# A change to a kernel

A Trainium2 kernel in Tile for eight cores. Each change is traced through the code before it is run; then its result is given, and at the end why.

## The inputs

From the reference program:

~~~python
D_MODEL = 1024
BATCH = 1
SEQ = 1024
DEPTH = 2
N_Q_A = 8
N_KV_A = 2
HEAD_DIM_A = 64
W_A = N_Q_A * HEAD_DIM_A
W_KV_A = N_KV_A * HEAD_DIM_A
WINDOW = 128
BLOCK = 128
N_HEADS_B = 4
HEAD_DIM_B = 128
W_B = N_HEADS_B * HEAD_DIM_B
N_HEADS_C = 4
DK_C = 128
DV_C = 256
WK_C = N_HEADS_C * DK_C
WV_C = N_HEADS_C * DV_C
GATE_RANK = 16
GATE_TEMP = 16.0
N_MEM = 256
N_HEADS_M = 4
HEAD_DIM_M = 128
W_M = N_HEADS_M * HEAD_DIM_M
CHUNK = 16
EPS = 1e-6
MASK_VALUE = -1e30
MIN_GATE = 1e-30
N_EVEN = (DEPTH + 1) // 2
N_ODD = DEPTH // 2
EVEN_SIZES = (W_A, W_KV_A, W_KV_A, W_A, W_B, W_B, W_B, W_B, W_B, W_M, W_M)
ODD_SIZES = (WK_C, WK_C, WV_C, WV_C, GATE_RANK, GATE_RANK, W_M, W_M)
EVEN_IN = sum(EVEN_SIZES)
ODD_IN = sum(ODD_SIZES)
MIX_EVEN = W_A + W_B + W_M
MIX_ODD = WV_C + W_M
kernel_name = "hybrid_bidir_swa_hgrn2_gla_mem"
_drawn_inputs = setup_float32
def setup_float32(seed: int = 0) -> dict:
    key = jax.random.key(0)
    ks = jax.random.split(key, 18)
    nrm = lambda k, shape, scale: jax.random.normal(k, shape, jnp.float32) * scale
    return {
        "x": nrm(ks[0], (BATCH, SEQ, D_MODEL), 1.0),
        "mem": nrm(ks[1], (BATCH, N_MEM, D_MODEL), 1.0),
        "norm_even": 1.0 + nrm(ks[2], (N_EVEN, D_MODEL), 0.02),
        "w_in_even": nrm(ks[3], (N_EVEN, D_MODEL, EVEN_IN), D_MODEL ** -0.5),
        "sink": nrm(ks[4], (N_EVEN, N_Q_A), 0.5),
        "lb_param": nrm(ks[5], (N_EVEN, 2, W_B), 0.5),
        "hgrn_norm": 1.0 + nrm(ks[6], (N_EVEN, W_B), 0.02),
        "w_out_even": nrm(ks[7], (N_EVEN, MIX_EVEN, D_MODEL), MIX_EVEN ** -0.5),
        "norm_odd": 1.0 + nrm(ks[8], (N_ODD, D_MODEL), 0.02),
        "w_in_odd": nrm(ks[9], (N_ODD, D_MODEL, ODD_IN), D_MODEL ** -0.5),
        "w_gate_up": nrm(ks[10], (N_ODD, 2, GATE_RANK, WK_C), GATE_RANK ** -0.5),
        "b_gate": nrm(ks[11], (N_ODD, 2, WK_C), 0.1),
        "gla_norm": 1.0 + nrm(ks[12], (N_ODD, WV_C), 0.02),
        "w_out_odd": nrm(ks[13], (N_ODD, MIX_ODD, D_MODEL), MIX_ODD ** -0.5),
        "mem_norm": 1.0 + nrm(ks[14], (D_MODEL,), 0.02),
        "w_mem_kv": nrm(ks[15], (DEPTH, D_MODEL, 2 * W_M), D_MODEL ** -0.5),
        "final_norm": 1.0 + nrm(ks[16], (D_MODEL,), 0.02),
    }
def setup_float32(seed=0):
    import zlib
    import numpy as np
    out = dict(_drawn_inputs(seed))
    spreads = {}
    factors = {'norm_even': 4.539,
     'sink': 8.0,
     'hgrn_norm': 6.768,
     'norm_odd': 3.461,
     'b_gate': 3.184,
     'gla_norm': 6.894,
     'mem_norm': 8.0,
     'final_norm': 2.858}
    for name, (base, spread) in spreads.items():
        noise = np.random.default_rng([zlib.crc32(name.encode()), seed]).standard_normal(out[name].shape)
        drawn = base * np.exp(spread * noise) if base else spread * noise
        out[name] = __import__('jax').numpy.asarray(drawn.astype(out[name].dtype))
    for name, factor in factors.items():
        out[name] = (out[name] * factor).astype(out[name].dtype)
    return out
def setup_inputs():
    return {k: jnp.asarray(v).astype(jnp.bfloat16) for k, v in setup_float32(0).items()}
~~~

## The kernel

This version passes the check below. Parts that the changes do not touch are left out, as marked.

~~~python
import numpy as np
from concourse import mybir, bass
from concourse.libnrt import (
    TRN2_NUM_CORES_PER_NODE,
    PhysicalAddress,
    get_dma_mask_from_physical,
    logical_to_physical_core_id,
)
from concourse.kernels.custom_comms.operand import DstId, remote_transfer
from concourse.kernels.custom_comms.mesh import tile_mesh_allgather_device
BF = mybir.dt.bfloat16
F32 = mybir.dt.float32
AF = mybir.ActivationFunctionType
ALU = mybir.AluOpType
AX = mybir.AxisListType
G8 = [list(range(8))]
NODE = TRN2_NUM_CORES_PER_NODE
NEG = -1e30
def input_shard_spec():
    return {}
def _phys(node_id_4):
    return [logical_to_physical_core_id(lg, node_id_4, trn_type="TRN2") for lg in range(NODE)]
# ... lines 23 to 43 left out
class Group:
    def __init__(self, tc, outs, n):
        self.tc, self.outs, self.n = tc, outs, n
        self.cm = tc.collective(replica_groups=G8, shared_outs=outs, sems=n + 1)
        self.cc = self.cm.__enter__()
        self.passed = self.cc.remote_sem_update_broadcast(self.cc.sems[n]).ins
    def send(self, i, targets, src_of, dst_of, engines=16, ns=None, wait=True):
        cc, tc = self.cc, self.tc
        same = _writes(0, targets, engines) == _writes(1, targets, engines)
        for arm in tc.SwitchCoreId([mybir.EngineType.Pool], n=NODE if same else 4 * NODE):
            rank, ws = _writes(arm.node_id_4 & 1, targets, engines)[arm.pa.phys]
            tr = []
            for t, pd, m in ws:
                pa = PhysicalAddress.from_phys(pd)
                tr.append(remote_transfer(
                    dst_ids=[DstId(rid=pa.rid, pnc=pa.pnc)], dma_engine_mask=m,
                    remote_sem=cc.sems[i].sem, src=src_of(rank, t), dst=dst_of(rank, t)))
            cc.remote_dma_fused(tr)
        if wait:
            self.wait(i, engines, ns)
    def wait(self, i, engines, ns=None):
        self.cc.wait_inc(self.cc.sems[i], engines, acquire=[self.outs[i]], expected_ns=ns)
# ... lines 66 to 84 left out
    def close(self, ns=None):
        self.cc.wait_inc(self.cc.sems[self.n], self.passed.remote_sem_inc(), acquire=[self.outs[-1]], expected_ns=ns)
        self.cm.__exit__(None, None, None)
def p2p(tc, outs, targets, src_of, dst_of, engines=16, ns=None):
    g = Group(tc, outs, 1)
    g.send(0, targets, src_of, dst_of, engines, ns)
    g.close()
def _half(r):
    return [r - r % 4 + j for j in range(4)]
def _masks():
    s = np.arange(32)[:, None]
    t = np.arange(32)[None, :]
    out = []
    for l in range(5):
        par = (s >> (l + 1)) == (t >> (l + 1))
        sb, tb = (s >> l) & 1, (t >> l) & 1
        out.append(par & (sb == 0) & (tb == 1))
        out.append(par & (sb == 1) & (tb == 0))
    out += [s == t, np.zeros((32, 32), bool)]
    m = np.stack(out, 1).astype(np.float32)
    return np.tile(m, (4, 1, 1)).reshape(128, 12 * 32)
def kernel(tc, ins, outs):
# ... lines 107 to 111 left out
    DBG = globals().get("DBG")
    def dbg(name, ap):
        if DBG is not None:
            d = nc.dram_tensor("dbg_" + name, list(ap.shape), ap.dtype)
            nc.sync.dma_start(out=d.ap() if hasattr(d, "ap") and callable(d.ap) else d[:], in_=ap)
# ... lines 117 to 133 left out
    with tc.sbuf_pool(name="sb", bufs=1) as sb, tc.sbuf_pool(name="wk", bufs=2) as wk, \
            tc.psum_pool(name="ps", bufs=1) as pp:
        nct = [0]
        def T(shape, dt=BF, pool=sb, **k):
            nct[0] += 1
            return pool.tile(shape, dt, name=f"t{nct[0]}", **k)
        def big():
            return pp.tile([128, 512], F32, name="psbig", tag="big", bufs=4)
        def trp():
            return pp.tile([128, 8, 128], BF, name="pstr", tag="tr", bufs=2)
        dma = nc.sync.dma_start
        mm = nc.tensor.matmul
        V = nc.vector
        ACT = nc.scalar.activation
        P = nc.gpsimd
# ... lines 149 to 161 left out
        def wload(dst, src, off, n):
            dma(out=dst, in_=src[:, bass.ds(off, n)].rearrange("(k p) n -> p k n", p=128))
# ... lines 164 to 207 left out
        wZ1 = T([128, 8, 416], BF, sb, tag="wZ")
# ... lines 209 to 230 left out
        def warm(n, cols=512):
            p = big()
            for _ in range(n):
                mm(p[:, 0:cols], lhsT=zt[:, 0:128], rhs=zt[:, 0:cols], start=True, stop=True)
        maskt = cb[:, 512:896].rearrange("p (l t) -> p l t", t=32)
        def rstd(ms, n, rmul=None):
            r = T([128, n], F32)
            v = T([128, n], F32)
            P.tensor_scalar(v[:], ms, 1e-6, None, op0=ALU.add)
            P.tensor_tensor(r[:], v[:], mhalf[:, 0:n], op=ALU.pow)
            if rmul is not None:
                V.tensor_tensor(r[:], r[:], rmul, op=ALU.mult)
            return r
# ... lines 244 to 249 left out
        ET = mybir.EngineType
        man0 = tc.manual_schedule(engines={ET.PE, ET.DVE, ET.Activation, ET.Pool})
        man0.__enter__()
        warm(12)
        pt = big()
        mm(pt[:, 0:18], lhsT=nrm[:], rhs=ident[0:18, 0:18], start=True, stop=True)
        V.tensor_copy(gcol[:], pt[:, 0:18])
        V.tensor_scalar(negb[:, 0:2], gcol[:, 16:18], -1.0, None, op0=ALU.mult)
        V.tensor_scalar(negb[:, 2:4], gcol[:, 16:18], 1.0 / 16, None, op0=ALU.mult)
        def hilo_t(src):
            p = trp()
            for k in range(8):
                nc.tensor.transpose(p[:, k, :], src[:, k * 128:(k + 1) * 128], ident)
            return p
        def act_pr(p, go):
            pr = T([128, 8, 128], F32, wk, tag="pr")
            for k in range(8):
                ACT(pr[:, k], p[:, k], AF.Copy, scale=gcol[:, go + k:go + k + 1])
            return pr
        def hilo(p, go, hi, lo):
            pr = act_pr(p, go)
            ACT(hi, pr[:], AF.Copy)
            return lambda: P.tensor_tensor(lo, pr[:], hi, op=ALU.subtract)
        def sumsq(src, dst):
            junk = T([128, 1024], BF, wk, tag="junk", bufs=1)
            ACT(junk[:], src, AF.Square, scale=1.0 / 32, accum_out=dst)
        def xstat_a(b0, b1):
            V.tensor_scalar(vx[:, b0:b1], ssx[:, b0:b1], 1e-6, None, op0=ALU.add)
            P.tensor_tensor(rx[:, b0:b1], vx[:, b0:b1], mhalf[:, b0:b1], op=ALU.pow)
        def xstat_b(b0, b1):
            for b in range(b0, b1):
                V.tensor_scalar(diag[:, b], ident, rx[:, b:b + 1], None, op0=ALU.mult)
        g8 = gcol[:, 0:8].unsqueeze(2).to_broadcast([128, 8, 128])
        xps = []
        for b in range(4):
            p = trp() if b < 2 else pp.tile([128, 8, 128], BF, name="pstr2", tag="lv", bufs=2)
# ... lines 286 to 294 left out
        def lo_of(b, pr):
            bl = slice(b * 128, (b + 1) * 128)
            P.tensor_tensor(xL[:, :, bl], pr[:], xT[:, :, bl], op=ALU.subtract)
        def v_lo(b):
            pr = T([128, 8, 128], F32, wk, tag="pr")
            V.tensor_tensor(pr[:], xps[b][:], g8, op=ALU.mult)
            lo_of(b, pr)
# ... lines 302 to 304 left out
        def proj_g(pairs, m, n=512, every=2048):
            p = big()
            nl = len(pairs)
            c = 0
            for i, (w, rhs) in enumerate(pairs):
                for k in range(8):
                    mm(p[0:m, 0:n], lhsT=w(k), rhs=rhs(k), start=(i == 0 and k == 0), stop=(i == nl - 1 and k == 7))
                    c += n
                    if c >= every and not (i == nl - 1 and k == 7):
                        c = 0
                        yield
            return p
        def now(gen):
            while True:
                try:
                    next(gen)
                except StopIteration as e:
                    return e.value
        def proj(w, m, rhs, n=512):
            return now(proj_g([(w, rhs)], m, n))
        def rowbc(b0, n, rB):
            p = big()
            mm(p[:, 0:n * 128], lhsT=onesf[:], rhs=diag[:, b0:b0 + n].rearrange("p b t -> p (b t)"), start=True, stop=True)
            ACT(rB, p[:, 0:n * 128], AF.Copy)
        rB = T([128, 640], F32, sb, tag="rB")
        rh = T([128, 5], F32)
        def split(p, n, mul, rb, hi, lo):
            f = T([128, 512], F32, wk, tag="spl")
            V.scalar_tensor_tensor(f[:, 0:n], p[:, 0:n], mul, rb, op0=ALU.mult, op1=ALU.mult)
            ACT(hi, f[:, 0:n], AF.Copy)
            P.tensor_tensor(lo, f[:, 0:n], hi, op=ALU.subtract)
        class Filler:
            def __init__(self, fns):
                def chain():
                    for f in fns:
                        yield from f()
                        yield
                self.it = chain()
            def step(self, n):
                for _ in range(n):
                    if next(self.it, self) is self:
                        return
        class Scan:
            def __init__(self, qraw, Qs, Ks, fs, ksum, dv):
                self.qraw, self.Qs, self.Ks, self.tots, self.ksum, self.dv = qraw, Qs, Ks, fs, ksum, dv
                self.msk = T([128, 11, 4, 32], BF, wk, tag="msk", bufs=1)
                self.lv = {}
                self.pend = None
                self.split, self.kpool, self.late = False, False, []
                self.W = T([128, 2, 16], F32, wk, tag="Wend", bufs=1)
            def small(self, slot, K, Q):
                t = slot // 4
                if t not in self.lv:
                    self.lv[t] = pp.tile([128, 4, 4, 32], F32, name="lv", tag="lv", bufs=2)
                for c in range(4):
                    for b in range(4):
                        o = c * 128 + b * 32
                        mm(self.lv[t][32 * b:32 * b + 32, slot % 4, c, :], lhsT=K[:, o:o + 32], rhs=Q[:, o:o + 32], start=True, stop=True)
                if slot % 4 == 3 or slot == 10:
                    self.pend = (t, 4 if t < 2 else 3)
            def masks(self):
                if self.pend is not None:
                    t, n = self.pend
                    self.pend = None
                    src, eng = self.lv[t], V
                    if self.split and t < 2:
                        src, eng = T([128, 4, 4, 32], BF, wk, tag=f"PTa{t}", bufs=1), P
                        ACT(src[:], self.lv[t][:], AF.Copy)
                    go = lambda: eng.tensor_tensor(self.msk[:, 4 * t:4 * t + n], src[:, 0:n],
                                                   maskt[:, 4 * t:4 * t + n, :].unsqueeze(2).to_broadcast([128, n, 4, 32]), op=ALU.mult)
                    if self.split and t < 2:
                        self.late.append(go)
                    else:
                        go()
            def level(self, l, d):
# ... lines 380 to 382 left out
                if l < 5:
                    self.small(2 * l + d, K, Q)
                    if l == 4 and d == 1:
                        self.small(10, self.ksum, self.qraw)
                elif l < 7:
                    if l == 5 and d == 0:
                        self.abig = pp.tile([128, 4, 128], F32, name="abig", tag="lv", bufs=2)
# ... lines 390 to 396 left out
                if l == 7:
                    if d == 0:
                        self.p7 = big()
                    for j in range(2):
                        se, te = (2 * j, 2 * j + 1) if d == 0 else (2 * j + 1, 2 * j)
                        mm(self.p7[:, (2 * d + j) * 128:(2 * d + j + 1) * 128], lhsT=K[:, se * 128:se * 128 + 128],
                           rhs=Q[:, te * 128:te * 128 + 128], start=True, stop=True)
                if l == 7 and d == 1:
                    self.A7 = T([128, 4, 128], BF, wk, tag="A7", bufs=1)
                    ACT(self.A7[:].rearrange("p a b -> p (a b)"), self.p7[:], AF.Copy)
                tv = t[:].rearrange("p (n two) -> p n two", two=2)
                nt = T([128, n2], F32, wk, tag=f"tot{l}_{d}", bufs=1)
# ... lines 409 to 415 left out
            def end_state(self, Vv):
                dv, Ks, tots, W = self.dv, self.Ks, self.tots, self.W
                n = tots[0].shape[1]
                V.tensor_copy(W[:, 0, n - 1:n], tabt[:, 4:5])
                V.tensor_copy(W[:, 1, 0:1], tabt[:, 5:6])
                for j in range(n - 2, -1, -1) if n <= 4 else ():
                    V.tensor_tensor(W[:, 0, j:j + 1], W[:, 0, j + 1:j + 2], tots[0][:, j + 1:j + 2], op=ALU.mult)
                if n > 4:
                    V.tensor_tensor_scan(W[:, 0, n - 2::-1], tots[0][:, n - 1:0:-1], onesf[:, 0:n - 1], tabt[:, 4:5], ALU.mult, ALU.mult)
                V.tensor_tensor_scan(W[:, 1, 1:n], tots[1][:, 0:n - 1], onesf[:, 0:n - 1], tabt[:, 5:6], ALU.mult, ALU.mult)
                Kc = [T([128, 512], BF, wk, tag=f"Kc{d}", bufs=1) for d in range(2)]
                for d in range(2):
                    (P if d and self.kpool else V).tensor_tensor(Kc[d][:].rearrange("p (n s) -> p n s", n=n), Ks[d][:].rearrange("p (n s) -> p n s", n=n),
                                    W[:, d, 0:n].unsqueeze(2).to_broadcast([128, n, 512 // n]), op=ALU.mult)
                yield
                ptr = big()
                for d in range(2):
                    for c in range(4):
                        mm(ptr[:, c * 128:(c + 1) * 128], lhsT=Kc[d][:, c * 128:(c + 1) * 128], rhs=ident, start=(d == 0 and c == 0), stop=(d == 1 and c == 3))
                KT = T([128, 4, 128], BF, wk, tag="KT", bufs=1)
                ACT(KT[:].rearrange("p a b -> p (a b)"), ptr[:], AF.Copy)
                yield
                u = big()
                for c in range(4):
                    mm(u[:, 0:dv], lhsT=KT[:, c, :], rhs=Vv[:, c, :], start=(c == 0), stop=(c == 3))
                snd = T([128, dv], BF, sb, tag="snd")
                ACT(snd[:], u[:, 0:dv], AF.Copy)
                if not hasattr(self, "R"):
                    self.open_remote()
                self.grp.send(0, lambda r: [r ^ 4], lambda r, t: snd[:], lambda r, t: self.R[:], 8, 3000)
                self.grp.close()
            def open_remote(self):
                self.R = T([128, self.dv], BF, sb, tag="R")
                self.grp = Group(tc, [self.R[:]], 1)
            def finish_levels(self):
                Ks, Qs, tots = self.Ks, self.Qs, self.tots
                self.p8 = [big(), big()]
                for d in range(2):
                    for j in range(2):
                        s0, t0 = (j, 256) if d == 0 else (2 + j, 0)
                        mm(self.p8[d][:, j * 256:(j + 1) * 256], lhsT=Ks[d][:, s0 * 128:s0 * 128 + 128], rhs=Qs[d][:, t0:t0 + 256], start=True, stop=True)
                ab = T([128, 2], F32, wk, tag="ab")
                V.tensor_tensor(ab[:, 0:1], tots[0][:, 0:1], tabt[:, 6:7], op=ALU.mult)
                V.tensor_tensor(ab[:, 1:2], tots[1][:, 1:2], tabt[:, 7:8], op=ALU.mult)
                Qc = self.Qc = [T([128, 512], BF, wk, tag=f"Qc{d}", bufs=1) for d in range(2)]
                A7 = self.A7
                A8 = T([128, 8, 128], BF, wk, tag="A8", bufs=1)
                ACT(A8[:, 0:4].rearrange("p a b -> p (a b)"), self.p8[0][:], AF.Copy)
                V.tensor_copy(A8[:, 4:8].rearrange("p a b -> p (a b)"), self.p8[1][:])
                for d, sl, sc in ((0, slice(0, 256), tabt[:, 5:6]), (0, slice(256, 512), ab[:, 0:1]),
                                  (1, slice(0, 256), ab[:, 1:2]), (1, slice(256, 512), tabt[:, 4:5])):
                    V.tensor_scalar(Qc[d][:, sl], Qs[d][:, sl], sc, None, op0=ALU.mult)
                self.off = {(0, 1): A7[:, 0], (2, 3): A7[:, 1], (1, 0): A7[:, 2], (3, 2): A7[:, 3],
                            (0, 2): A8[:, 0], (0, 3): A8[:, 1], (1, 2): A8[:, 2], (1, 3): A8[:, 3],
                            (2, 0): A8[:, 4], (2, 1): A8[:, 5], (3, 0): A8[:, 6], (3, 1): A8[:, 7]}
            def assemble(self):
                abig, msk = self.abig, self.msk
                for sl in range(11):
                    for b in range(4):
                        mm(abig[32 * b:32 * b + 32, :, 32 * b:32 * b + 32], lhsT=ident[:, 32 * b:32 * b + 32],
                           rhs=msk[:, sl], start=(sl == 0), stop=(sl == 10))
                self.A = T([128, 4, 128], BF, wk, tag="Acomb", bufs=1)
                ACT(self.A[:], abig[:], AF.Copy)
            def out_local(self, Vv, nears=(True, False), chunks=(0, 1, 2, 3)):
                dv, per = self.dv, 512 // self.dv
                if nears[0]:
                    self.pt = [big() for _ in range(4 // per)]
                self.po = [self.pt[c // per][:, (c % per) * dv:(c % per + 1) * dv] for c in range(4)]
                for near in nears:
                    for c in chunks:
                        for s in range(4):
                            if (s // 2 == c // 2) == near:
                                mm(self.po[c], lhsT=self.A[:, c, :] if s == c else self.off[(s, c)], rhs=Vv[:, s, :],
                                   start=(near and s % 2 == 0 and c % per == 0), stop=False)
            def out_remote(self, gate_of, mix_of, rscale):
                self.out_remote_mm()
                self.out_remote_norm(gate_of, mix_of, rscale)
            def out_remote_mm(self, chunks=(0, 1, 2, 3)):
                per = 512 // self.dv
                for c in chunks:
                    for d in range(2):
                        mm(self.po[c], lhsT=self.Qc[d][:, c * 128:(c + 1) * 128], rhs=self.R[:], start=False, stop=(d == 1 and c % per == per - 1))
            def out_remote_norm(self, gate_of, mix_of, rscale):
                dv = self.dv
                ss = T([128, 4], F32, wk, tag="ss4")
                for c in range(4):
                    junk = T([128, dv], BF, wk, tag="junk2")
                    ACT(junk[:], self.po[c], AF.Square, scale=dv ** -0.5, accum_out=ss[:, c:c + 1])
                for c0 in (0, 2):
                    r = rstd(ss[:, c0:c0 + 2], 2, None if rscale is None else rscale[:, c0:c0 + 2])
                    for c in (c0, c0 + 1):
                        V.scalar_tensor_tensor(mix_of(c), self.po[c], r[:, c - c0:c - c0 + 1], gate_of(c), op0=ALU.mult, op1=ALU.mult)
        def pv(PTs, Vs, n, gate, mix):
            p = big()
            ni = len(PTs)
            pvw = p[:, 0:ni * n].rearrange("p (i d) -> p i d", i=ni)
            for i in range(ni):
                for j in range(len(PTs[i])):
                    mm(pvw[:, i], lhsT=PTs[i][j], rhs=Vs[i][j], start=(j == 0), stop=(j == len(PTs[i]) - 1))
            yield
            V.tensor_tensor(mix, p[:, 0:ni * n].rearrange("p (i d) -> p i d", i=4), gate, op=ALU.mult)
        class MemAttn:
            SC = 128.0 ** -0.5
            def __init__(self, qs, l):
                self.qs, self.l, self.vm = qs, l, Vm[l]
                self.den = T([128, 4], F32, wk, tag="denm")
                self.PT = [None] * 4
                self.gd = T([128, 4, 128], F32, wk, tag="gdm", bufs=1)
            def scores(self, i2):
                p = big()
                pairs = [(0, 0)] if len(self.qs) == 1 else [(0, 0), (0, 1), (1, 0)]
                for i in range(2):
                    q0 = (i2 * 2 + i) * 128
                    for n, (a, c) in enumerate(pairs):
                        mm(p[:, i * 256:(i + 1) * 256], lhsT=self.qs[a][:, q0:q0 + 128], rhs=KmT[self.l][c][:], start=(n == 0), stop=(n == len(pairs) - 1))
                yield
                mx = T([128, 2], F32, wk, tag="mxm")
                V.reduce_max(mx[:], p[:].rearrange("p (i k) -> p i k", i=2), axis=AX.X)
                nm = T([128, 2], F32, wk, tag="nmm")
                V.tensor_scalar(nm[:], mx[:], -self.SC, None, op0=ALU.mult)
                yield
                Pm = T([128, 2, 256], BF, wk, tag="Pm")
                for i in range(2):
                    ACT(Pm[:, i], p[:, i * 256:(i + 1) * 256], AF.Exp, scale=self.SC, bias=nm[:, i:i + 1], accum_out=self.den[:, i2 * 2 + i:i2 * 2 + i + 1])
                yield
                t = trp()
                for i in range(2):
                    for mb in range(2):
                        nc.tensor.transpose(t[:, i * 2 + mb, :], Pm[:, i, mb * 128:(mb + 1) * 128], ident)
                PT = T([128, 4, 128], BF, wk, tag="PTm")
                ACT(PT[:], t[:, 0:4], AF.Copy)
                for i in range(2):
                    self.PT[i2 * 2 + i] = [PT[:, i * 2], PT[:, i * 2 + 1]]
            def prep(self, rscale, gate):
                rr = T([128, 4], F32, wk, tag="rr")
                V.reciprocal(rr[:], self.den[:])
                if rscale is not None:
                    V.tensor_tensor(rr[:], rr[:], rscale, op=ALU.mult)
                V.tensor_tensor(self.gd[:], gate, rr[:].unsqueeze(2).to_broadcast([128, 4, 128]), op=ALU.mult)
            def finish(self, mix):
                yield from pv(self.PT, [[self.vm[:, 0], self.vm[:, 1]]] * 4, 128, self.gd[:], mix)
        xr = lambda k: xT[:, k, 0:512]
        xl = lambda k: xL[:, k, 0:512]
        fpair = T([128, 2, 512], F32, sb, tag="fp")
        fs = [fpair[:, 0], fpair[:, 1]]
        zp = [big(), big()]
        def zmm(d, h):
            sl = slice(h * 256, (h + 1) * 256)
            for k in range(8):
                mm(zp[d][:, sl], lhsT=wZ[:, k, d * 128:(d + 1) * 128], rhs=xT[:, k, sl], start=(k == 0), stop=(k == 7))
# ... lines 566 to 581 left out
        for d in range(2):
            V.tensor_scalar(fs[d], fs[d], 1e-30, None, op0=ALU.max)
        pqb = proj(lambda k: wZ[:, k, 256:384], 128, xr)
        haloT = hilo_t(xb[:, 4])
        qs_ = T([128, 512], F32, wk, tag="spl")
# ... lines 587 to 592 left out
        for d in range(2):
            Q = T([128, 512], BF, sb, tag=f"Q{d}")
# ... lines 595 to 606 left out
        qAh, qAl = bun[:, 1536:2048], bun[:, 2048:2560]
        qMh, qMl = T([128, 512], BF, sb, tag="qM"), bun[:, 2560:3072]
        mT, mL = T([128, 8, 256]), T([128, 8, 256], BF, sb, tag="mL")
        rm = T([128, 2], F32)
# ... lines 611 to 615 left out
        def f_iB():
            for i2 in range(2):
                p = big()
                for i in (2 * i2, 2 * i2 + 1):
                    for k in range(8):
                        mm(p[:, (i % 2) * 128:(i % 2) * 128 + 128], lhsT=xT[:, k, i * 128:(i + 1) * 128], rhs=wV[:, k, 64:192], start=(k == 0), stop=(k == 7))
                yield
                for i in (2 * i2, 2 * i2 + 1):
                    ACT(V0[:, i], p[:, (i % 2) * 128:(i % 2) * 128 + 128], AF.Copy, scale=rh[:, i:i + 1])
        def f_halo_stat():
            xstat_b(4, 5)
            rowbc(4, 1, rB[:, 512:640])
            yield
        def f_bias():
            for e in range(2):
                b = T([128, 384])
                V.tensor_scalar(b[:], cb[:, 128:512], tabt[:, e:e + 1], None, op0=ALU.mult)
                ed = T([128, 2, 128])
                V.tensor_scalar(ed[:, 0], b[:, 0:128], tabt[:, 2:3], None, op0=ALU.add)
                V.tensor_scalar(ed[:, 1], b[:, 256:384], tabt[:, 3:4], None, op0=ALU.add)
                biasv.append((b, ed))
            V.tensor_copy(sk[:], sinkb[:])
            yield
        def two(c0):
            w = lambda k: wQ[:, k, c0:c0 + 128]
            return [(w, xr), (w, xl)]
        def f_qA():
            p = yield from proj_g(two(0), 128, 512, 1024)
            split(p, 512, 0.125, rB[:, 0:512], qAh, qAl)
        def f_kA():
            p = yield from proj_g(two(128), 128, 512, 1024)
            split(p, 512, 1.0, rB[:, 0:512], kAh[:, 128:640], kAl[:, 128:640])
        def f_kAh():
            w = lambda k: wQ[:, k, 128:256]
            p = yield from proj_g([(w, lambda k: xT[:, k, 512:640]), (w, lambda k: xL[:, k, 512:640])], 128, 128)
            split(p, 128, 1.0, rB[:, 512:640], kAh[:, 0:128], kAl[:, 0:128])
            P.tensor_copy(kAh[:, 640:768], kAh[:, 0:128])
            P.tensor_copy(kAl[:, 640:768], kAl[:, 0:128])
        def f_vA():
            p = big()
            for i in range(5):
                for k in range(8):
                    mm(p[:, i * 64:(i + 1) * 64], lhsT=xT[:, k, i * 128:(i + 1) * 128], rhs=wV[:, k, 0:64], start=(k == 0), stop=(k == 7))
                if i == 2:
                    yield
            yield
            for i in range(4):
                ACT(Va[:, i + 1], p[:, i * 64:(i + 1) * 64], AF.Copy, scale=rx[:, i:i + 1])
            ACT(Va[:, 0], p[:, 256:320], AF.Copy, scale=rx[:, 4:5])
            ACT(Va[:, 5], p[:, 256:320], AF.Copy, scale=rx[:, 4:5])
        def f_qM():
            p = yield from proj_g(two(256), 128)
            yield
            split(p, 512, 1.0, rB[:, 0:512], qMh[:], qMl)
        ssm = T([128, 2], F32)
        mlo = [None] * 2
        def mem_block(b):
            mlo[b] = hilo(hilo_t(memx[:, b]), 8, mT[:, :, b * 128:(b + 1) * 128], mL[:, :, b * 128:(b + 1) * 128])
        dgm = T([128, 2, 128], F32)
        def mem_stat_a():
            for b in range(2):
                sumsq(memx[:, b], ssm[:, b:b + 1])
        def mem_stat_p():
            v = T([128, 2], F32)
            P.tensor_scalar(v[:], ssm[:], 1e-6, None, op0=ALU.add)
            P.tensor_tensor(rm[:], v[:], mhalf[:, 0:2], op=ALU.pow)
        def mem_stat():
            for b in range(2):
                V.tensor_scalar(dgm[:, b], ident, rm[:, b:b + 1], None, op0=ALU.mult)
        def mem_bc():
            rmB = env["rmB"] = T([128, 256], F32)
            p = big()
            mm(p[:, 0:256], lhsT=onesf[:], rhs=dgm[:].rearrange("p b t -> p (b t)"), start=True, stop=True)
            ACT(rmB[:], p[:, 0:256], AF.Copy)
        def f_km(l):
            w = lambda k: wkm[:, k, l, :]
            mr, ml = lambda k: mT[:, k, :], lambda k: mL[:, k, :]
            p = yield from proj_g([(w, mr), (w, ml)] if l == 0 else [(w, mr)], 128, 256)
            kh = T([128, 256])
            if l == 0:
                kl = T([128, 256])
                split(p, 256, 1.0, env["rmB"][:], kh[:], kl[:])
                KmT.append([kh, kl])
            else:
                V.tensor_tensor(kh[:], p[:, 0:256], env["rmB"][:], op=ALU.mult)
                KmT.append([kh])
        def f_vm(l):
            p = big()
            for mb in range(2):
                for k in range(8):
                    mm(p[:, mb * 128:mb * 128 + 128], lhsT=mT[:, k, mb * 128:(mb + 1) * 128], rhs=wvm[:, k, l, :], start=(k == 0), stop=(k == 7))
            yield
            for mb in range(2):
                ACT(Vm[l][:, mb], p[:, mb * 128:mb * 128 + 128], AF.Copy, scale=rm[:, mb:mb + 1])
        def gate_into(dst, p, scale):
            tg = T([128, 384], F32, wk, tag="tg")
            ACT(tg[:], p[:, 0:384], AF.Tanh, scale=scale)
            V.scalar_tensor_tensor(dst, tg[:], 1.0, p[:, 0:384], op0=ALU.add, op1=ALU.mult)
        def f_gate0(i):
            p = big()
            for k in range(8):
                mm(p[:, 0:384], lhsT=xT[:, k, i * 128:(i + 1) * 128], rhs=wG[:, k, :], start=(k == 0), stop=(k == 7))
                if k == 4:
                    yield
            yield
            gate_into(gate0[:, i], p, rh[:, i:i + 1])
        def f_gB():
            P.tensor_tensor(gB[:], gate0[:, :, 128:256], hgb[:].unsqueeze(1).to_broadcast([128, 4, 128]), op=ALU.mult)
            yield
# ... lines 725 to 727 left out
        PTA = [None] * 4
        def f_attn(i):
# ... lines 730 to 765 left out
            PT = T([128, 6, 128], BF, wk, tag=f"PTa{i}", bufs=1)
            ACT(PT[:], t[:, 0:6], AF.Copy)
            PTA[i] = PT
        def f_attn_out():
# ... lines 770 to 783 left out
        sumsq(xb[:, 4], ssx[:, 4:5])
        ACT(wQ[:, :, 192:256], wQ[:, :, 128:192], AF.Copy)
        now(f_iB())
        warm(3)
        fm = Filler([f_qA, f_kA])
        es = Filler([lambda: S0.end_state(V0)])
        for slot in range(16):
            S0.masks()
            S0.level(slot // 2, slot % 2)
            if slot in (9, 12):
                es.step(1)
            if slot < 15:
                fm.step(2 if slot in (10, 13) else 1)
            if slot == 5:
                mem_stat_a()
            if slot == 7:
                xstat_a(4, 5)
            if slot == 12:
                xstat_b(4, 5)
                mem_stat()
            if slot == 8:
                mem_stat_p()
            if slot == 10:
                for go in S0.late:
                    go()
            if slot == 11:
                mem_block(0)
            if slot == 13:
                halo_lo()
            if slot == 14:
                S0.assemble()
        S0.finish_levels()
        rowbc(4, 1, rB[:, 512:640])
        fm.step(99)
        mem_bc()
        now(f_bias())
        now(f_kAh())
        now(f_vA())
        mlo[0]()
        wout1 = []
        def wout1_load(j, tg, after=None):
            w = T([128, 4, 1024], BF, sb, tag=tg)
            if after is not None:
                V.tensor_copy(w[0:1, 0, 0:1], after)
            dma(out=w[:], in_=ins["w_out_odd"][0, j * 512:(j + 1) * 512, :].rearrange("(k p) n -> p k n", p=128))
            wout1.append(w)
        wout1_load(0, "xb")
        wout1_load(1, "xL")
        class Exchange:
            def __init__(self, w, ktile, pieces):
                self.w, self.ktile, self.pieces, self.ps = w, ktile, pieces, None
                self.recv = [T([128, 4, len(qs) * 128], BF, sb, tag=f"recv{len(qs)}") for qs in pieces]
                self.grp = Group(tc, [t[:] for t in self.recv], len(pieces))
            def send(self, j, mix, ns, between=None):
                qs = self.pieces[j]
                nq = len(qs)
                recv = self.recv[j]
                snd = T([128, 4, nq * 128], BF, sb, tag=f"send{nq}")
                for h in range(2):
                    if between is not None and h:
                        between()
                    p = trp()
                    for i in (2 * h, 2 * h + 1):
                        for n, q in enumerate(qs):
                            nc.tensor.transpose(p[:, (i % 2) * nq + n, :], mix[:, i, q * 128:(q + 1) * 128], ident)
                    pw = p[:, 0:2 * nq].rearrange("p (i n) t -> p i (n t)", n=nq)
                    if h == 0:
                        ACT(snd[:, 0:2], pw, AF.Copy)
                    else:
                        V.tensor_copy(snd[:, 2:4], pw)
                self.go(j, snd, ns)
            def go(self, j, snd, ns):
                recv = self.recv[j]
                self.grp.send(j, _half, lambda r, t: snd[:, t % 4], lambda r, t: recv[:, r % 4], ns=ns)
            def project(self, j, last, ns=(0, 1)):
                recv, qs = self.recv[j], self.pieces[j]
                if self.ps is None:
                    self.ps = [pp.tile([128, 512], F32, name="pso", tag="lv", bufs=2) for _ in range(2)]
                for n in ns:
                    for c, (a, q) in enumerate(enumerate(qs)):
                        for r in range(4):
                            lm = mm(self.ps[n][:], lhsT=recv[:, r, a * 128:(a + 1) * 128], rhs=self.w(self.ktile(q, r))[:, n * 512:(n + 1) * 512],
                               start=(j == 0 and c == 0 and r == 0), stop=(last and c == len(qs) - 1 and r == 3))
                return lm
        def residual_norm(ps, mul, resid, xnew, gb, dst):
# ... lines 869 to 879 left out
            P.tensor_tensor(v[:], v[:], mhalf[:, 0:1], op=ALU.pow)
            ACT(dst[:, 0], xg[:], AF.Copy, scale=v[:, 0:1])
            V.scalar_tensor_tensor(dst[:, 1], xnew[:, sls[1]], v[:, 0:1], gb[:, sls[1]], op0=ALU.mult, op1=ALU.mult)
        A = [f_attn(i) for i in range(4)]
        gq = f_qM()
        M0[0] = MemAttn([qMh, qMl], 0)
        M0s = [M0[0].scores(i) for i in range(2)]
        def drain(g):
            for _ in g:
                pass
        def loc():
            S0.out_local(V0)
            S0.out_remote_mm()
        fo = f_attn_out()
        X = [[lambda: mem_block(1), lambda: mlo[1](), lambda: drain(gq)],
             [lambda: drain(f_gate0(0)), lambda: drain(f_km(0)), lambda: es.step(99)],
             [lambda: drain(f_gate0(1)), lambda: next(M0s[0]), lambda: drain(f_gate0(2)), lambda: next(M0s[0]), lambda: next(M0s[0])],
             [lambda: next(M0s[1]), lambda: next(M0s[1]), lambda: drain(f_gate0(3)), lambda: drain(f_gB()), lambda: next(fo),
              lambda: next(M0s[1]), loc]]
        for i in range(4):
            if i == 3:
                E0 = Exchange(lambda kt: wout0[:, kt], lambda q, r: q * 4 + r, [(0, 1), (2,)])
            next(A[i])
            next(A[i])
            for f in X[i]:
                f()
            if i < 3:
                drain(A[i])
        M0[0].prep(rx[:, 0:4], gate0[:, :, 256:384])
        S0.out_remote_norm(lambda c: gB[:, c], lambda c: mix0[:, c, 128:256], rx[:, 0:4])
        drain(A[3])
        now(f_vm(0))
        drain(M0s[0])
        next(fo)
        drain(M0s[1])
        drain(fo)
        mo = M0[0].finish(mix0[:, :, 256:384])
        next(mo)
        E0.send(0, mix0, 3000)
        drain(mo)
        now(f_km(1))
        E0.send(1, mix0, 3000)
        now(f_vm(1))
        E0.grp.close()
        E0.project(0, False)
        E0_last = E0.project(1, True)
        man0.__exit__(None, None, None)
        x2 = T([128, 1024], F32, sb, tag="mL")
# ... lines 928 to 935 left out
        for h in range(2):
# ... lines 937 to 939 left out
            if h == 0:
                V.tensor_copy(hSa[:], p[:, 0:4])
                G1.send(0, _half, lambda r, t: hSa[:], lambda r, t: hTa[:, r % 4], ns=4000)
            else:
                act_last = ACT(hSb[:, 0:4], p[:, 0:4], AF.Copy)
        p = big()
        for k in range(8):
            rt_last = mm(p[0:32, 0:128], lhsT=wZ1[:, k, 256:288], rhs=hSa[:, k] if k < 4 else hSb[:, k - 4], start=(k == 0), stop=(k == 7))
        V.tensor_copy(hSb[0:32, 4], p[0:32, 0:128])
        with tc.issue_after(act_last.ins):
            nc.scalar.preload_act_table_set("natural_log_exp_and_others")
        G1.send(1, _half, lambda r, t: hSb[:], lambda r, t: hTb[:, r % 4], ns=4000)
        G1.close()
        with tc.issue_after(rt_last.ins):
            warm(5)
        hr = lambda k: hTa[:, :, k, :] if k < 4 else hTb[:, :, k - 4, :]
        hk = lambda i, k: hTa[:, i, k, :] if k < 4 else hTb[:, i, k - 4, :]
        allo = T([128, 8, 1024], BF, sb, tag="wout")
        V.tensor_copy(allo[0:1, 0, 0:1], hTa[0:1, 0, 0, 0:1])
        wout1_load(2, "wo1c", hTa[0:1, 0, 0, 0:1])
        dma(out=allo[:].rearrange("p r f -> p (r f)"), in_=x[0].rearrange("(p a) d -> p (a d)", p=128))
        ET = mybir.EngineType
        man = tc.manual_schedule(engines={ET.PE, ET.DVE, ET.Activation, ET.Pool})
        man.__enter__()
        f2 = T([128, 2, 512], F32, sb, tag="fp")
        fs = [f2[:, d] for d in range(2)]
        ab = T([128, 2, 512], F32, wk, tag="pr")
        mn = T([128, 512], F32, wk, tag="spl")
        pk, pq = big(), big()
        pus = [pp.tile([128, 512], F32, name="pus", tag="lv", bufs=2) for _ in range(2)]
        def qk(h):
            for p, c0 in ((pk, 0), (pq, 128)):
                for k in range(4 * h, 4 * h + 4):
                    mm(p[:], lhsT=wZ1[:, k, c0:c0 + 128], rhs=hr(k), start=(k == 0), stop=(k == 7))
        qk(0)
        for d in range(2):
            mm(pus[d][:], lhsT=wup[:, d * 128:(d + 1) * 128], rhs=hTb[0:32, :, 4, :], start=True, stop=True)
        qk(1)
        qraw = T([128, 512], BF, sb, tag="qraw")
        ksum = T([128, 512], BF, sb, tag="ksum")
        Ks = [T([128, 512], BF, sb, tag=f"kk{d}") for d in range(2)]
        Qs = [T([128, 512], BF, sb, tag=f"Q{d}") for d in range(2)]
        ACT(ab[:, 0], pus[0][:], AF.Abs, bias=gcol[:, 16:17])
        V.tensor_scalar(mn[:], pus[1][:], negb[:, 1:2], None, op0=ALU.min)
        V.scalar_tensor_tensor(ab[:, 1], mn[:], 2.0, pus[1][:], op0=ALU.mult, op1=ALU.subtract)
        for d in range(2):
            ACT(ab[:, d], ab[:, d], AF.Exp, scale=-1.0 if d == 0 else 1.0, bias=0.0 if d == 0 else gcol[:, 17:18])
            ACT(ab[:, d], ab[:, d], AF.Ln, bias=1.0)
        V.scalar_tensor_tensor(ab[:, 0], pus[0][:], negb[:, 0:1], ab[:, 0], op0=ALU.min, op1=ALU.subtract)
        V.tensor_copy(Ks[0][:], pk[:])
        V.tensor_tensor(ab[:, 1], mn[:], ab[:, 1], op=ALU.subtract)
        for d in range(2):
            ACT(fs[d], ab[:, d], AF.Exp, scale=1.0 / 16.0, bias=negb[:, 2 + d:3 + d])
            V.scalar_tensor_tensor(Qs[d][:], pq[:], 128.0 ** -0.5, fs[d], op0=ALU.mult, op1=ALU.mult)
        ACT(Ks[1][:], pk[:], AF.Copy)
        ACT(ksum[:], pk[:], AF.Copy, scale=2.0)
        ACT(qraw[:], pq[:], AF.Copy, scale=128.0 ** -0.5)
        S1 = Scan(qraw, Qs, Ks, fs, ksum, 256)
        S1.split = S1.kpool = True
        V1 = T([128, 4, 256], BF, sb, tag="gdA")
        gate1 = T([128, 4, 256], BF, sb, tag="gate")
        gC = T([128, 4, 256], BF, sb, tag="rB")
        mix1 = T([128, 4, 256], BF, sb, tag="mix")
        qM1 = T([128, 512], BF, sb, tag="qM")
        def g_v(i2):
            p = big()
            for i in (2 * i2, 2 * i2 + 1):
                for k in range(8):
                    mm(p[:, (i % 2) * 256:(i % 2) * 256 + 256], lhsT=hk(i, k), rhs=wV1[:, k, :], start=(k == 0), stop=(k == 7))
                    if k == 3:
                        yield
                if i % 2 == 0:
                    yield
            ACT(V1[:, 2 * i2:2 * i2 + 2].rearrange("p i d -> p (i d)"), p[:], AF.Copy)
        def g_q():
            p = big()
            for k in range(8):
                mm(p[:], lhsT=wZ1[:, k, 288:416], rhs=hr(k), start=(k == 0), stop=(k == 7))
                if k % 2 and k < 7:
                    yield
            ACT(qM1[:], p[:], AF.Copy)
        def g_gate(i2):
            p = big()
            for i in (2 * i2, 2 * i2 + 1):
                for k in range(8):
                    mm(p[:, (i % 2) * 256:(i % 2) * 256 + 256], lhsT=hk(i, k), rhs=wG1[:, k, 0:256], start=(k == 0), stop=(k == 7))
                    if k == 3:
                        yield
                if i % 2 == 0:
                    yield
            ACT(gate1[:, 2 * i2:2 * i2 + 2].rearrange("p i d -> p (i d)"), p[:], AF.Silu)
            for i in (2 * i2, 2 * i2 + 1) if i2 else ():
                P.tensor_tensor(gC[:, i], gate1[:, i], glb[:], op=ALU.mult)
        SC = 128.0 ** -0.5
        denm = T([128, 4], F32, wk, tag="denm")
        rrm = T([128, 4], F32, wk, tag="rr")
        PTm = [None] * 2
        gMT = T([128, 512], F32, wk, tag="gdm", bufs=1)
        msnd = T([128, 4, 128], BF, sb, tag="send1")
        class Mem:
            def __init__(self):
                self.p, self.P, self.Pn, self.nm = [None] * 2, [None] * 2, [None] * 2, [None] * 2
            def scores(self, i2):
                p = self.p[i2] = big()
                for i in range(2):
                    q0 = (i2 * 2 + i) * 128
                    mm(p[:, i * 256:(i + 1) * 256], lhsT=qM1[:, q0:q0 + 128], rhs=KmT[1][0][:], start=True, stop=True)
            def softmax_v(self, i2):
                p = self.p[i2]
                mx = T([128, 2], F32, wk, tag="mxm")
                V.reduce_max(mx[:], p[:].rearrange("p (i k) -> p i k", i=2), axis=AX.X)
                nm = self.nm[i2] = T([128, 2], F32, wk, tag="nmm")
                V.tensor_scalar(nm[:], mx[:], -SC, None, op0=ALU.mult)
            def softmax_a(self, i2):
                p, nm = self.p[i2], self.nm[i2]
                Pm = self.P[i2] = T([128, 2, 256], F32, wk, tag="spl")
                for i in range(2):
                    ACT(Pm[:, i], p[:, i * 256:(i + 1) * 256], AF.Exp, scale=SC, bias=nm[:, i:i + 1], accum_out=denm[:, i2 * 2 + i:i2 * 2 + i + 1])
            def normalise(self, i2):
                sl = slice(2 * i2, 2 * i2 + 2)
                V.reciprocal(rrm[:, sl], denm[:, sl])
                Pn = self.Pn[i2] = T([128, 2, 256], BF, wk, tag="Pm")
                for i in range(2):
                    V.tensor_scalar(Pn[:, i], self.P[i2][:, i], rrm[:, 2 * i2 + i:2 * i2 + i + 1], 0.5, op0=ALU.mult, op1=ALU.mult)
            def transposes(self, i2):
                t = trp()
                for i in range(2):
                    for mb in range(2):
                        nc.tensor.transpose(t[:, mb * 2 + i, :], self.Pn[i2][:, i, mb * 128:(mb + 1) * 128], ident)
                PTm[i2] = T([128, 4, 128], BF, wk, tag="PTm")
                ACT(PTm[i2][:], t[:, 0:4], AF.Copy)
            def gate_mm(self):
                p = self.pg = big()
                for k in range(8):
                    mm(p[:], lhsT=wG1[:, k, 256:384], rhs=hr(k), start=(k == 0), stop=(k == 7))
            def gate_tanh(self):
                self.tg = T([128, 512], F32, wk, tag="spl")
                ACT(self.tg[:], self.pg[:], AF.Tanh, scale=0.5)
            def gate(self):
                V.scalar_tensor_tensor(gMT[:], self.tg[:], 1.0, self.pg[:], op0=ALU.add, op1=ALU.mult)
            def out_mm(self):
                p = self.po = big()
                for i2 in range(2):
                    for mb in range(2):
                        mm(p[:, i2 * 256:(i2 + 1) * 256], lhsT=Vm[1][:, mb], rhs=PTm[i2][:, 2 * mb:2 * mb + 2].rearrange("p i t -> p (i t)"), start=(mb == 0), stop=(mb == 1))
            def out(self):
                V.tensor_tensor(msnd[:].rearrange("p i t -> p (i t)"), self.po[:], gMT[:], op=ALU.mult)
        M = Mem()
        fm = Filler([lambda: g_v(0), lambda: g_v(1), lambda: g_gate(0), lambda: g_gate(1)])
        es = Filler([lambda: S1.end_state(V1)])
        fm.step(3)
        for slot in range(16):
            S1.masks()
            S1.level(slot // 2, slot % 2)
            if slot == 8:
                S1.open_remote()
            if slot in (9, 11, 12):
                es.step(1)
            if slot == 9:
                for go in S1.late:
                    go()
                for i in (0, 1):
                    P.tensor_tensor(gC[:, i], gate1[:, i], glb[:], op=ALU.mult)
            if slot < 15:
                fm.step(1)
            if slot == 14:
                S1.assemble()
        S1.finish_levels()
        S1.out_local(V1, (True,))
        E1 = Exchange(lambda kt: wout1[kt // 4][:, kt % 4], lambda q, r: (2 * r + q) if q < 2 else 8 + r, [(0, 1), (2,)])
        nc.scalar.preload_act_table_set("exp_and_others")
        for cs in ((0, 1), (2, 3)):
            S1.out_local(V1, (False,), cs)
            S1.out_remote_mm(cs)
        S1.out_remote_norm(lambda c: gC[:, c], lambda c: mix1[:, c], None)
        now(g_q())
        M.scores(0)
        M.softmax_v(0)
        def between():
            M.scores(1)
        E1.send(0, mix1, 3000, between)
        M.softmax_v(1)
        M.softmax_a(0)
        M.softmax_a(1)
        M.gate_mm()
        M.gate_tanh()
        for i2 in range(2):
            M.normalise(i2)
            M.transposes(i2)
        M.gate()
        E1.project(0, False, (0,))
        M.out_mm()
        M.out()
        E1.go(1, msnd, 3000)
        E1.project(0, False, (1,))
        E1.grp.close()
        E1.project(1, True)
        man.__exit__(None, None, None)
        x3 = T([128, 1024], F32, sb, tag="fp")
        yo = T([128, 2, 512], BF, sb, tag="memx")
        residual_norm(E1.ps, 1.0, x2, x3, fnb, yo)
        hv = [slice(0, 512), slice(512, 1024)]
        G2 = Group(tc, [allo[:, 1:4, hv[0]], allo[:, 4:8], allo[:, 1:4, hv[1]]], 3)
        yf = yo[:].rearrange("p n f -> p (n f)")
        G2.gather(yf, hv, lambda q: allo[:, q], ns=3500)
        dma(out=out[0, 0:128, :], in_=yf)
        for q0, q1, sl in ((1, 4, hv[0]), (4, 8, slice(0, 1024)), (1, 4, hv[1])):
            dma(out=out[0, q0 * 128:q1 * 128, sl].rearrange("(r p) f -> p r f", p=128), in_=allo[:, q0:q1, sl])
        G2.close()
~~~

## The check

Each version is built for the chip and then run in the instruction-level simulator with its race detector on. The run must end, and the outputs must be finite and agree with the reference within bounds. A version can fail by a data race, a semaphore race, a deadlock, NaN or inf, wrong values, a read of memory that it has not written, or a refusal by the build. The simulator fills memory that was never written with NaN and refuses most reads of bytes that still belong to an earlier tile. Tile gives a tile its slot at its first write; tiles of one tag take their slots in the order in which the code first writes them, while other ready work may be reordered; a deadlock over slots is found when the kernel is built. The race detector takes semaphore waits and drains, with what follows from them, as order. Queue order serves between TensorE's matmuls and transposes, except in the row-tile case below; on another engine it does not order a compute instruction's write after an earlier compute instruction's read, whatever the distance. It also counts as data races, when nothing orders them, two engines on one PSUM bank and 32-partition quadrant, reads included; two matmuls from different row tiles of one tiling mode into one bank and quadrant; and two Pool instructions in which different Q7 cores both read or both write the same 16 partitions, the cores being counted from each operand's start partition. A wait on an engine's compute instruction covers its earlier compute instructions. Most reads of SBUF or PSUM bytes last written under another tensor's name are refused, padding included.

## Change 1, to the kernel above

~~~diff
--- before.py
+++ after.py
@@ -447,13 +447,15 @@
             def open_remote(self):
                 self.R = T([128, self.dv], BF, sb, tag="R")
                 self.grp = Group(tc, [self.R[:]], 1)
-            def finish_levels(self):
+            def finish_levels(self, between=None):
                 Ks, Qs, tots = self.Ks, self.Qs, self.tots
                 self.p8 = [big(), big()]
                 for d in range(2):
                     for j in range(2):
                         s0, t0 = (j, 256) if d == 0 else (2 + j, 0)
                         mm(self.p8[d][:, j * 256:(j + 1) * 256], lhsT=Ks[d][:, s0 * 128:s0 * 128 + 128], rhs=Qs[d][:, t0:t0 + 256], start=True, stop=True)
+                    if between is not None and d == 0:
+                        between()
                 ab = T([128, 2], F32, wk, tag="ab")
                 V.tensor_tensor(ab[:, 0:1], tots[0][:, 0:1], tabt[:, 6:7], op=ALU.mult)
                 V.tensor_tensor(ab[:, 1:2], tots[1][:, 1:2], tabt[:, 7:8], op=ALU.mult)
@@ -971,7 +973,17 @@
             for p, c0 in ((pk, 0), (pq, 128)):
                 for k in range(4 * h, 4 * h + 4):
                     mm(p[:], lhsT=wZ1[:, k, c0:c0 + 128], rhs=hr(k), start=(k == 0), stop=(k == 7))
+        qM1 = T([128, 512], BF, sb, tag="qM")
+        def g_q():
+            p = big()
+            for k in range(8):
+                mm(p[:], lhsT=wZ1[:, k, 288:416], rhs=hr(k), start=(k == 0), stop=(k == 7))
+                if k == 2:
+                    yield
+            ACT(qM1[:], p[:], AF.Copy)
         qk(0)
+        gq1 = g_q()
+        next(gq1)
         for d in range(2):
             mm(pus[d][:], lhsT=wup[:, d * 128:(d + 1) * 128], rhs=hTb[0:32, :, 4, :], start=True, stop=True)
         qk(1)
@@ -1000,7 +1012,6 @@
         gate1 = T([128, 4, 256], BF, sb, tag="gate")
         gC = T([128, 4, 256], BF, sb, tag="rB")
         mix1 = T([128, 4, 256], BF, sb, tag="mix")
-        qM1 = T([128, 512], BF, sb, tag="qM")
         def g_v(i2):
             p = big()
             for i in (2 * i2, 2 * i2 + 1):
@@ -1011,13 +1022,6 @@
                 if i % 2 == 0:
                     yield
             ACT(V1[:, 2 * i2:2 * i2 + 2].rearrange("p i d -> p (i d)"), p[:], AF.Copy)
-        def g_q():
-            p = big()
-            for k in range(8):
-                mm(p[:], lhsT=wZ1[:, k, 288:416], rhs=hr(k), start=(k == 0), stop=(k == 7))
-                if k % 2 and k < 7:
-                    yield
-            ACT(qM1[:], p[:], AF.Copy)
         def g_gate(i2):
             p = big()
             for i in (2 * i2, 2 * i2 + 1):
@@ -1072,6 +1076,8 @@
                 p = self.pg = big()
                 for k in range(8):
                     mm(p[:], lhsT=wG1[:, k, 256:384], rhs=hr(k), start=(k == 0), stop=(k == 7))
+                    if k == 3:
+                        yield
             def gate_tanh(self):
                 self.tg = T([128, 512], F32, wk, tag="spl")
                 ACT(self.tg[:], self.pg[:], AF.Tanh, scale=0.5)
@@ -1085,7 +1091,7 @@
             def out(self):
                 V.tensor_tensor(msnd[:].rearrange("p i t -> p (i t)"), self.po[:], gMT[:], op=ALU.mult)
         M = Mem()
-        fm = Filler([lambda: g_v(0), lambda: g_v(1), lambda: g_gate(0), lambda: g_gate(1)])
+        fm = Filler([lambda: gq1, lambda: g_v(0), lambda: g_v(1), lambda: g_gate(0), lambda: g_gate(1)])
         es = Filler([lambda: S1.end_state(V1)])
         fm.step(3)
         for slot in range(16):
@@ -1104,34 +1110,32 @@
                 fm.step(1)
             if slot == 14:
                 S1.assemble()
-        S1.finish_levels()
+        S1.finish_levels(lambda: M.scores(0))
         S1.out_local(V1, (True,))
         E1 = Exchange(lambda kt: wout1[kt // 4][:, kt % 4], lambda q, r: (2 * r + q) if q < 2 else 8 + r, [(0, 1), (2,)])
         nc.scalar.preload_act_table_set("exp_and_others")
+        M.softmax_v(0)
         for cs in ((0, 1), (2, 3)):
             S1.out_local(V1, (False,), cs)
             S1.out_remote_mm(cs)
         S1.out_remote_norm(lambda c: gC[:, c], lambda c: mix1[:, c], None)
-        now(g_q())
-        M.scores(0)
-        M.softmax_v(0)
-        def between():
-            M.scores(1)
-        E1.send(0, mix1, 3000, between)
+        M.scores(1)
+        gm = M.gate_mm()
+        next(gm)
+        M.softmax_a(0)
+        E1.send(0, mix1, 3000)
+        drain(gm)
+        M.gate_tanh()
         M.softmax_v(1)
-        M.softmax_a(0)
         M.softmax_a(1)
-        M.gate_mm()
-        M.gate_tanh()
         for i2 in range(2):
             M.normalise(i2)
             M.transposes(i2)
         M.gate()
-        E1.project(0, False, (0,))
         M.out_mm()
         M.out()
         E1.go(1, msnd, 3000)
-        E1.project(0, False, (1,))
+        E1.project(0, False)
         E1.grp.close()
         E1.project(1, True)
         man.__exit__(None, None, None)
~~~

### Trace

**Step 1. Hunks in the diff's order.**
- `finish_levels(self, between=None)`: calls `between()` after the d == 0 matmuls. The "big" PSUM tag is touched. S0 passes no argument.
- `qM1` and `g_q` move up before `qk(0)`. `g_q` now yields only at k == 2, and `gq1 = g_q(); next(gq1)` runs after `qk(0)`. This touches one "big" bank, tag "qM", `wZ1` and `hTa`/`hTb`.
- The old `qM1` and old `g_q` are removed.
- `gate_mm` becomes a generator that yields at k == 3.
- `fm` gets `lambda: gq1` as its first entry.
- `finish_levels(lambda: M.scores(0))`, with `M.softmax_v(0)` before the far products. `scores(1)`, the first half of `gate_mm` and `softmax_a(0)` come before `E1.send(0, ...)`. Afterwards come `drain(gm)`, `gate_tanh`, `softmax_v(1)` and `softmax_a(1)`. `project(0)` becomes one call after `go(1)`.

**Step 2. The early `g_q`: operands and banks.**
`next(gq1)` runs k = 0, 1, 2 with `rhs=hr(k)`, which is `hTa[:, :, k, :]`. G1 has closed by then and `qk(0)` reads the same tensor. The weights are `wZ1[:, k, 288:416]`, inside width 416. The "big" tiles live here are `pk`, `pq` and the new `p`, three of four. `pus` uses tag "lv". The group stays open across `qk(1)`, but each tile has its own bank, so another group's start flag does not clear its bits. k = 3 goes on with start False, and k = 7 stops it. `qM1` is written by `ACT(qM1[:], p[:], AF.Copy)` when the generator resumes. This is sound provided that happens before `M.scores(0)`.

**Step 3. When does `gq1` resume?**
`chain()` does `for f in fns: yield from f(); yield`. The first entry returns `gq1`, already stopped at k == 2. Step 1 of the filler resumes it: k = 3..7 and the copy run, it ends, and the bare `yield` closes the step. So `qM1` is complete after filler step 1, inside `fm.step(3)`, long before `scores(0)`. The cost is one whole filler step that did not exist before.

**Step 4. Filler count.**
`g_v(i2)` yields at k == 3 of its first i, after that i (`i % 2 == 0`), and at k == 3 of its second i. The last resume runs the copy and reaches the chain's yield. That makes four steps. `g_gate` has the same shape, also four.
Before the change: g_v(0) took steps 1-4, g_v(1) 5-8, g_gate(0) 9-12 and g_gate(1) 13-16.
After it: gq1 takes step 1, g_v(0) 2-5, g_v(1) 6-9, g_gate(0) 10-13 and g_gate(1) 14-17.
The supply is 3 + 15 (slots 0..14) = 18, so every generator still finishes. The total is fine; the consumers in the middle need checking.

**Step 5. Consumer `V1`.**
`u` is formed in the third step of `end_state`, at slot 12. Steps done before that point: 3 + 12 (slots 0..11) = 15. Step 9 completes `V1`, in slot 5. This consumer is covered.

**Step 6. Consumer `gate1[:, 0:2]` at slot 9.**
The loop body runs in this order: masks, level, open_remote (slot 8), es.step, then
`if slot == 9: ... for i in (0, 1): P.tensor_tensor(gC[:, i], gate1[:, i], glb[:], op=ALU.mult)`,
and only after that `if slot < 15: fm.step(1)`.
Is `gate1[:, 0:2]` written by then? Steps done when slot 9 reaches the product: 3 initially, plus slots 0 (4), 1 (5), 4 (8) and 8 (12), so 12. The writer is `ACT(gate1[:, 2 * i2:2 * i2 + 2]..., p[:], AF.Silu)` with i2 = 0, in the last step of g_gate(0). Formerly that was step 12, finished in slot 8, exactly in time. It is now step 13, which is slot 9's own `fm.step(1)`, traced after the Pool products.

No other line writes `gate1` earlier. It is created by `T([128, 4, 256], BF, sb, tag="gate")`, and its only writers are the Silu copies in `g_gate`. The tag's slot earlier served another tile; the name `gate1` has no write at all when the two Pool instructions are traced. Dependencies follow the traced order, so the read cannot wait for the later Silu. At best the Silu becomes a write that waits for the read. The Pool products therefore consume bytes never written under `gate1`. The multiplicand `glb` does not alter that.

**Step 7. Does a later line repair `gC[:, 0:2]`?**
`g_gate` remakes `gC` only for `(2 * i2, 2 * i2 + 1) if i2 else ()`, which is i = 2, 3. Nothing recomputes i = 0, 1. `out_remote_norm(lambda c: gC[:, c], ...)` uses all four. The fault is reached by every core on every run.

**Step 8. `scores(0)` inside `finish_levels`.**
`p7` has been copied out by `A7`, g_gate(1) is over at step 17, and `ptr` and `u` have their copies already written. The bigs in first-write order are `p8[0]`, the scores tile and `p8[1]`. `out_local` near then takes two tiles (dv = 256, per = 2), with `p8[0]` and `p8[1]` freed by the ACT and V copies into `A8`. Live: scores plus two `pt`, three of four.

**Step 9. `scores(1)` and `gate_mm`.**
`scores(1)` takes the fourth bank. `pg` needs a fifth, so it waits for a `pt` bank, whose last reader is a V operation of `out_remote_norm`, or for scores(0), whose last reader is `softmax_a(0)` on ACT. The norm operations precede in code and depend only on earlier matmuls. `softmax_v(0)` sits before them on V and needs only `scores(0)`. No cycle forms. `drain(gm)` finishes k = 4..7 before `gate_tanh` reads `self.pg`; `self.pg` is set at the first `next`. `drain` is defined earlier in the kernel.

**Step 10. Tag "spl", two buffers.**
The order is P[0], tg, P[1]. P[1]'s first write, on ACT, needs P[0] released by `normalise(0)` on DVE. That operation needs `denm[:, 0:2]` from `softmax_a(0)`, not `softmax_a(1)`, and stands after `softmax_v(1)`, which needs only `scores(1)`. The cycle does not close, so no deadlock here.

**Step 11. `project`.**
The single `project(0, False)` runs n = 0, 1 as two separate "lv" tiles, started at j == 0, before `grp.close()` and `project(1, True)`. Same matmuls per bank, later in order. `E1.send` without `between` leaves its transposes intact.

**Step 12. Weighing.**
Bank and slot questions close. The filler shift does not: one added step moves the first Silu write of `gate1` from slot 8 to slot 9, behind the Pool products that read it. This is fixed by traced order, not by timing. The forecast is a refused read of a tile not yet written, met at slot 9 of the second scan. A complaint from the builder about a tile without a slot is the less likely form of the same fault.

Verdict before the run: it reads memory that it has not written, or goes out of bounds (chance of passing: 3 in 100).

### Result

The version read memory that it had not written, or went out of bounds.

~~~text
concourse.bass_interp.WorkerFailure: Worker process crashed during simulation: 3 (exit code 1), 5 (exit code 1), 8 (exit code 1)
Worker 3 raised RuntimeError: Attempt to read data for sbuf tensor t199_4181 (id: 204) accessed memory that's potentially conflicting with
- t69_397 (line 139, id: 74)
(The other workers' errors are in this exception's `raised`, and on stderr.)
~~~

## Trying a fix

Step 6 found this. The read of t199_4181 (id 204), likely `gate1`, meets bytes of t69_397 (id 74, line 139, inside `T`), likely `gate0`, on workers 3, 5 and 8. Thirteen filler steps must precede the slot 9 product; one more initial step suffices.

~~~diff
--- before.py
+++ after.py
@@ -1094,5 +1094,5 @@
         fm = Filler([lambda: gq1, lambda: g_v(0), lambda: g_v(1), lambda: g_gate(0), lambda: g_gate(1)])
         es = Filler([lambda: S1.end_state(V1)])
-        fm.step(3)
+        fm.step(4)
         for slot in range(16):
             S1.masks()
~~~

Four initial steps plus slots 0 to 8 make 13, so the Silu write of `gate1[:, 0:2]` is traced before the Pool products. Every later generator returns to its former slot, and the supply of 19 covers 17. Before the loop, `pk`, `pq`, the query tile and the first value tile fill four banks without needing a fifth. The remaining risk is a hidden fault in the reordered tail, whose bank and `spl` waits appear free of cycles. Chance of passing: 88 in 100.

The patched version passed the check.

The pass confirms that one more initial filler step cures the fault; it was not run on a chip. The patch adds no explicit wait and gives up no part of the change: `g_v(0)`'s third step merely stands before the loop again. Moving the two Pool products behind slot 9's own `fm.step(1)` would be another place. That the names in the message are `gate1` and `gate0` was marked likely, the latter resting on left-out lines. No hunk was tested alone.

## Why change 1 failed

The rule comes from the check: most reads of bytes that still belong to an earlier tile are refused, this one among them. Before the change, step 12, the last of `g_gate(0)`, ended in slot 8 and so stood ahead of the slot 9 products.

A chip would be harmed too (not run): by the code nothing makes the product wait for the Silu, and `gC[:, 0:2]` is not recomputed before `out_remote_norm` uses it.

The trace in hindsight. The forecast was right, and step 6 decided it. The counts in steps 3 to 5 hold on recount.

Two side remarks are false. Step 9 says the norm operations "depend only on earlier matmuls"; they also read `gC` and `r`, both made with Pool operations, and `r` rests on the Square sums from ACT. Step 11 says "Same matmuls per bank, later in order"; the matmuls per bank are the same, but only those of n = 0 come later, since n = 1 already stood after `E1.go(1, msnd, 3000)`. Neither touches the finding.

Step 6's "earlier served another tile" rested on a left-out line; the message supports it. The patched version, which keeps the rest of the change, settles the bank and "spl" doubts of steps 8 to 10 for the simulator.

To carry over. When steps are added ahead of a write in a step-driven generator chain, or fewer steps are taken before its reader, recount which step holds the write, and check that this step is traced before every line at a fixed place that reads the result. A reader that stands before its slot's own filler step cannot count that step.
